# A change to a kernel

A Trainium2 kernel in Tile. Each change is traced through the code before it is run; then its result is given, and at the end why.

## The inputs

From the reference program:

~~~python
D_MODEL = 1024
BATCH = 1
SEQ = 512
DEPTH = 1
DEC_BATCH = 1
DEC_SEQ = 64
PAST_LEN = 512
CHUNK = 64
Q_BLOCK = 128
MIX_WIDTH = D_MODEL
RET_WIDTH = MIX_WIDTH // 2
DIFF_WIDTH = MIX_WIDTH - RET_WIDTH
RET_HEADS = 4
RET_DK = RET_WIDTH // RET_HEADS
RET_DV = RET_WIDTH // RET_HEADS
DIFF_HEADS = 4
DIFF_DV = DIFF_WIDTH // DIFF_HEADS
DIFF_DK = DIFF_DV // 2
ROT_DIM = DIFF_DK // 4
ROPE_THETA = 500000.0
RET_THETA = 10000.0
D_FF = 2816
EPS = 1e-6
IN_SPLITS = [RET_WIDTH, 2 * RET_WIDTH, 3 * RET_WIDTH, 4 * RET_WIDTH,
             4 * RET_WIDTH + DIFF_WIDTH, 4 * RET_WIDTH + 2 * DIFF_WIDTH]
IN_COLS = 4 * RET_WIDTH + 3 * DIFF_WIDTH
kernel_name = "hybrid_retention_diffattn_macaron_stream_step"
_drawn_inputs = setup_inputs
def setup_inputs(seed: int = 0) -> dict:
    key = jax.random.key(seed)
    ks = iter(jax.random.split(key, 32))
    def nrm(shape, scale):
        return jax.random.normal(next(ks), shape, jnp.float32) * scale
    def gain(shape):
        return 1.0 + nrm(shape, 0.05)
    return {
        'x_prompt': nrm((BATCH, SEQ, D_MODEL), 1.0),
        'x_sample': nrm((DEC_BATCH, DEC_SEQ, D_MODEL), 1.0),
        'state_ret': nrm((DEPTH, DEC_BATCH, RET_HEADS, RET_DK, RET_DV), 1.0),
        'cache_diff_k': nrm((DEPTH, DEC_BATCH, PAST_LEN, DIFF_HEADS, 2, DIFF_DK), 1.0),
        'cache_diff_v': nrm((DEPTH, DEC_BATCH, PAST_LEN, DIFF_HEADS, DIFF_DV), 1.0),
        'ffn1_pre_g': gain((DEPTH, D_MODEL)),
        'ffn1_w_gate': nrm((DEPTH, D_MODEL, D_FF), D_MODEL ** -0.5),
        'ffn1_w_up': nrm((DEPTH, D_MODEL, D_FF), D_MODEL ** -0.5),
        'ffn1_w_down': nrm((DEPTH, D_FF, D_MODEL), D_FF ** -0.5),
        'ffn1_post_g': gain((DEPTH, D_MODEL)),
        'mix_pre_g': gain((DEPTH, D_MODEL)),
        'w_in': nrm((DEPTH, D_MODEL, IN_COLS), D_MODEL ** -0.5),
        'ret_norm_g': gain((DEPTH, RET_HEADS, RET_DV)),
        'diff_lq1': nrm((DEPTH, DIFF_DK), 0.1),
        'diff_lk1': nrm((DEPTH, DIFF_DK), 0.1),
        'diff_lq2': nrm((DEPTH, DIFF_DK), 0.1),
        'diff_lk2': nrm((DEPTH, DIFF_DK), 0.1),
        'diff_norm_g': gain((DEPTH, DIFF_DV)),
        'w_out': nrm((DEPTH, MIX_WIDTH, D_MODEL), MIX_WIDTH ** -0.5),
        'mix_post_g': gain((DEPTH, D_MODEL)),
        'ffn2_pre_g': gain((DEPTH, D_MODEL)),
        'ffn2_w_gate': nrm((DEPTH, D_MODEL, D_FF), D_MODEL ** -0.5),
        'ffn2_w_up': nrm((DEPTH, D_MODEL, D_FF), D_MODEL ** -0.5),
        'ffn2_w_down': nrm((DEPTH, D_FF, D_MODEL), D_FF ** -0.5),
        'ffn2_post_g': gain((DEPTH, D_MODEL)),
    }
def setup_inputs(seed=0):
    import zlib
    import numpy as np
    out = dict(_drawn_inputs(seed))
    spreads = {}
    factors = {'ret_norm_g': 2.711,
     'diff_lk1': 2.703,
     'ffn2_post_g': 3.602,
     'diff_lq2': 2.791,
     'diff_lk2': 3.87,
     'diff_norm_g': 3.012}
    for name, (base, spread) in spreads.items():
        noise = np.random.default_rng([zlib.crc32(name.encode()), seed]).standard_normal(out[name].shape)
        drawn = base * np.exp(spread * noise) if base else spread * noise
        out[name] = jnp.asarray(drawn.astype(out[name].dtype))
    for name, factor in factors.items():
        out[name] = (out[name] * factor).astype(out[name].dtype)
    return out
~~~

## The kernel

This version passes the check below. Parts that the changes do not touch are left out, as marked.

~~~python
import math
from contextlib import ExitStack
import numpy as np
import concourse.bacc as bacc
import concourse.bass as bass
import concourse.tile as tile
from concourse import mybir
from concourse.bass_utils import run_bass_kernel_spmd
F32 = mybir.dt.float32
F32R = mybir.dt.float32r
AF = mybir.ActivationFunctionType
ALU = mybir.AluOpType
AX = mybir.AxisListType
P = 128
D = 1024
KT = D // P
TP, TS = 512, 64
T = TP + TS
HOFF = (0, 256)
# ... lines 20 to 26 stand in the diff
BIG, IN_FFN = 16, 4
EPS = 1e-6
LAM_INIT = 0.8 - 0.6 * math.exp(-0.3 * 0)
DK = 128
RSCALE = DK ** -0.5
MASKED = -1e30
# ... lines 33 to 39 stand in the diff
QK_BUFS = 5
WARM = 11
V_PS = (("vd", 0),)
N2 = 7
def pair_shuffle(step, rows):
    return [(i ^ step) if i < rows else i for i in range(32)]
NB = (((0, 0, 128), (1, 128, 128)), ((2, 0, 128), (3, 128, 128), (4, 256, 64)))
class Weights:
    LOADS = {"P1": (0,), "P5": (0, 1, 2), "P6": (0, 1, 2), "P3": (0, 1, 2, 3)}
    def __init__(self, nc, raw_pool, w_pool):
        self.nc, self.raw, self.pool, self.raw2 = nc, raw_pool, w_pool, None
        self.parts, self.src, self.loaded, self.done = [], [], [], []
    def add(self, ap, nk, both=False):
        first = len(self.parts)
        for k in range(0, nk, RK):
            self.parts.append(("plain", len(self.src)))
            self.src.append((ap[:, k:min(k + RK, nk), :], both and len(self.src) % 3 > 0))
        return list(range(first, len(self.parts)))
    def unit(self, ap):
        return {"ap": ap, "load": {}}
    def add_fast(self, unit, name):
        for b in self.LOADS.get(name, ()):
            if b not in unit["load"]:
                unit["load"][b] = len(self.src)
                self.src.append((unit["ap"][b], b in (1, 2)))
        self.parts.append((name, unit))
        return [len(self.parts) - 1]
    def load(self, raw=None):
        ap, second = self.src[len(self.loaded)]
        if raw is None:
            raw = self.raw2.tile([P, 512], F32, tag="raw2", name="raw2") if second else \
                self.raw.tile([P, 512], F32, tag="raw", name="raw")
        size = ap.shape[1] * ap.shape[2]
        self.nc.sync.dma_start(out=raw[:, :size].rearrange("p (k c) -> p k c", k=ap.shape[1]), in_=ap)
        self.loaded.append(raw)
    def ensure(self, upto, ahead=RAW_BUFS):
        while len(self.done) <= min(upto, len(self.parts) - 1):
            self.part(ahead)
    def part(self, ahead=RAW_BUFS):
        nc = self.nc
        kind, what = self.parts[len(self.done)]
        last = what if kind == "plain" else max(what["load"][b] for b in self.LOADS.get(kind, (0,)))
        while len(self.loaded) < min(last + ahead, len(self.src)) or len(self.loaded) <= last:
            self.load()
        then = None
        if kind == "plain":
            ap = self.src[what][0]
            raw = self.loaded[what][:, :ap.shape[1] * ap.shape[2]]
        else:
            block = {b: self.loaded[i] for b, i in what["load"].items() if i < len(self.loaded)}
            tt = nc.vector.tensor_tensor
            if kind == "P5":
                what["sum"] = self.raw2.tile([P, 512], F32, tag="raw2", name="wsum")
                tt(what["sum"], block[1], block[2], ALU.add)
            elif kind == "P6":
                tt(what["sum"], what["sum"], block[0], ALU.subtract)
                then = lambda: tt(block[1], block[0], block[1], ALU.subtract)
            elif kind == "P3":
                tt(what["sum"], block[3], what["sum"], ALU.subtract)
            raw = {"P1": block.get(0), "P7": block.get(1), "P4": block.get(2), "P2": block.get(3)}.get(kind)
            if raw is None:
                raw = what["sum"]
        hi = self.pool.tile([P, 512], F32R, tag="whi", name="whi")
        lo = self.pool.tile([P, 512], F32R, tag="wlo", name="wlo")
        n = raw.shape[1]
        nc.scalar.copy(hi[:, :n], raw)
        nc.vector.tensor_tensor(lo[:, :n], raw, hi[:, :n].bitcast(F32), ALU.subtract)
        if then:
            then()
        self.done.append((hi, lo))
    def get(self, i):
        return [t.rearrange("p (k c) -> p k c", k=RK) for t in self.done[i]]
    def kts(self, i):
        return self.src[self.parts[i][1]][0].shape[1]
    def get_fast(self, i):
        return [t.rearrange("p (k c) -> p k c", k=4) for t in self.done[i]]
class Tagged:
    def __init__(self, pool, bufs):
        self.pool, self.bufs = pool, bufs
    def tile(self, shape, dtype, tag, name):
        return self.pool.tile(shape, dtype, tag=tag, name=name, bufs=self.bufs)
class Layer:
    IN_ORDER = [("vd", 0), ("qd", 0), ("kd", 0), ("qd", 1), ("kd", 1), ("vd", 1), ("kr", 0), ("qr", 0), ("vr", 0),
                ("kr", 1), ("qr", 1), ("vr", 1), ("gr", 0), ("gr", 1)]
    def __init__(self, nc, tc, ctx, io):
        self.nc, self.tc, self.io = nc, tc, io
        pool = lambda name, bufs=1, **k: ctx.enter_context(tc.tile_pool(name=name, bufs=bufs, **k))
        self.const = pool("const")
        self.bigs = pool("big", BIG)
        self.rp = pool("rp", 2)
        self.n2 = pool("n2", N2)
        self.w = Weights(nc, pool("raw", RAW_BUFS), pool("w", W_BUFS))
        self.pm = pool("pm", 2, space=bass.MemoryType.PSUM)
        self.ps = pool("ps", 4, space=bass.MemoryType.PSUM)
        self.spill = pool("spill", 1, space=bass.MemoryType.DRAM).tile([P, KT, T], F32, name="xspill")
        self.turn = 0
        self.bg, self.count = [], 0
        self.edges, self.r_pre, self.natural = [], [None, None], False
        self.rnat = [self.const.tile([P, 3], F32, name=f"rnat{i}") for i in range(2)]
    def big(self, name, dtype=F32):
        return self.bigs.tile([P, 2, T], dtype, tag="b", name=name)
    def cut(self, t, half):
        return t[:, :, HOFF[half]:HOFF[half] + HN[half]]
    def pair_tmp(self, half, name, n=None):
        t = self.n2.tile([P, 2, HN[1]], F32, tag="n2", name=name)
        return t[:, :, :n or HN[half]]
    def ps1(self, name):
        return self.ps.tile([P, 512], F32, tag="ps", name=name)
    def split(self, hi, lo, src):
        self.nc.scalar.copy(hi, src)
        self.nc.vector.tensor_tensor(lo, src, hi.bitcast(F32), ALU.subtract)
    def newton(self, out, v, y):
        nc = self.nc
        nc.vector.tensor_tensor(out, y, y, ALU.mult)
        nc.vector.scalar_tensor_tensor(out, v, -0.5, out, ALU.mult, ALU.mult)
        nc.vector.scalar_tensor_tensor(out, out, 1.5, y, ALU.add, ALU.mult)
    def rsqrt(self, out, ssq, scale, tmps):
        nc = self.nc
        v, y = tmps
        m = ssq.shape[0]
        nc.scalar.activation(y, ssq, AF.Abs_reciprocal_sqrt, bias=self.eps[:m], scale=scale)
        nc.vector.tensor_scalar(v, ssq, scale, EPS, ALU.mult, ALU.add)
        self.newton(out, v, y)
    def square(self, acc, half, t, name):
        nc = self.nc
        sq = self.pair_tmp(half, f"sq_{name}")
        nc.scalar.activation(sq, t, AF.Square)
        if acc is None:
            return sq
        nc.vector.tensor_tensor(acc, acc, sq, ALU.add)
        return acc
    def inv_rms(self, half, acc, name, natural=None):
        nc, n = self.nc, HN[half]
        ps = self.ps1(f"ssq_{name}")
# ... lines 174 to 177 left out
        for i, a in enumerate(accs):
            nc.tensor.matmul(ps[:, :n], lhsT=self.ones, rhs=a, start=i == 0, stop=i == len(accs) - 1)
        if natural is not None:
# ... lines 181 to 183 left out
            for i, (b, off, m) in enumerate(blocks):
                for ai, a in enumerate(accs):
                    nc.tensor.matmul(pn[:m, i:i + 1], lhsT=a[:, off:off + m], rhs=self.ones[:, 0:1],
                                     start=ai == 0, stop=ai == len(accs) - 1)
            v = self.const.tile([P, cols], F32, name=f"natv{half}")
            y = self.const.tile([P, cols], F32, name=f"naty{half}")
            for c0, c1, m in ((0, 2, P), (2, 3, TS))[:1 + half]:
                self.rsqrt(out[:m, c0:c1], pn[:m, c0:c1], 1.0 / D, (v[:m, c0:c1], y[:m, c0:c1]))
        r = self.rp.tile([P, HN[1]], F32, tag=f"r{half}", name=f"r_{name}")[:, :n]
        vy = self.pair_tmp(half, "vy")
        self.rsqrt(r, ps[:, :n], 1.0 / D, (vy[:, 0, :], vy[:, 1, :]))
        return r
    def gain_of(self, g, j, kk):
        return self.gain[:, g, 2 * j + kk:2 * j + kk + 1]
    def pre_pair(self, half, j, g, h):
        nc = self.nc
        if j == len(h):
            h.append((self.big("hhi", F32R), self.big("hlo", F32R)))
        hi, lo = (self.cut(t, half) for t in h[j])
        x = self.x[half][j]
        for kk in range(2):
            gs = self.gain_of(g, j, kk)
            self.last_hi = nc.scalar.activation(hi[:, kk, :], x[:, kk, :], AF.Copy, scale=gs)
            nc.vector.scalar_tensor_tensor(lo[:, kk, :], x[:, kk, :], gs, hi[:, kk, :].bitcast(F32),
                                           ALU.mult, ALU.subtract)
# ... lines 209 to 211 left out
    def reload_x(self, src):
        tiles = [self.big(f"x{j}") for j in range(4)]
        for j, t in enumerate(tiles):
            self.nc.gpsimd.dma_start(out=t, in_=src[:, 2 * j:2 * j + 2, :])
        self.set_x(tiles)
    def pre_rms(self, half, name, natural=None):
# ... lines 218 to 221 left out
    def late_rms(self, half):
        if self.r_pre[half] is None and self.first_hi:
# ... lines 224 to 226 left out
        elif self.r_pre[half] is None:
            self.r_pre[half] = self.pre_rms(half, "pre", (self.rnat[half], NB[half]) if self.natural else None)
    def sublayer_out(self, y, acc, half, j, g):
        t = y[half][j]
        if j == 3 and g == 5:
            last = self.pair_tmp(half, "sq_last")
            for kk in range(2):
                self.nc.scalar.activation(last[:, kk, :], t[:, kk, :], AF.Square)
                if kk == 0:
# ... lines 236 to 241 left out
        for kk in range(2):
            self.nc.scalar.activation(t[:, kk, :], t[:, kk, :], AF.Copy, scale=self.gain_of(g, j, kk))
    def boundary(self, half, y, acc, pre_g, after):
        nc, n = self.nc, HN[half]
# ... lines 246 to 249 left out
        for j in range(4):
            x, t = self.x[half][j], y[half][j]
            nc.vector.tensor_tensor(t, t, r, ALU.mult)
            if pre_g is None and j == 3:
                for kk in range(2):
                    nc.vector.tensor_tensor(x[:, kk, :], x[:, kk, :], t[:, kk, :], ALU.add)
            else:
                nc.vector.tensor_tensor(x, x, t, ALU.add)
            if pre_g is None:
                for kk in range(2):
                    (nc.sync, nc.scalar)[kk].dma_start(out=self.io[f"y{half}"][:, 2 * j + kk, :], in_=x[:, kk, :])
            else:
                self.pre_pair(half, j, pre_g, h)
                if half == 1 and pre_g == 2:
                    if j % 2 == 0:
                        self.hs.append(self.n2.tile([P, 4, 2, TS], F32R, tag="n2", name="hs"))
                    for part in range(2):
                        nc.scalar.copy(self.hs[j // 2][:, 2 * (j % 2):2 * (j % 2) + 2, part, :], h[j][part][:, :, TP:])
# ... lines 268 to 272 left out
    def turn_x(self, out):
        for b in range(2):
            for c in range(2):
# ... lines 276 to 280 left out
                self.nc.scalar.copy(out[b][:, c, :], ps)
    def turn_y(self, y, yn, j, kks=(0, 1)):
        for kk in kks:
            for b in range(2):
                kt = 2 * j + kk
                self.nc.tensor.transpose(yn[b][:, kt // 4, kt % 4 * P:(kt % 4 + 1) * P],
                                         y[j][:, kk, b * P:(b + 1) * P], self.ident)
# ... lines 288 to 290 left out
    def finish_natural(self, y, accs, x):
# ... lines 292 to 296 left out
        for b in range(2):
            for i, a in enumerate(accs):
                nc.tensor.matmul(pn[:, b:b + 1], lhsT=a[:, b * P:(b + 1) * P], rhs=self.ones[:, 0:1],
                                 start=i == 0, stop=i == len(accs) - 1)
        self.turn_y(y, yn, 3, (1,))
        r, v, t = (self.const.tile([P, 2], F32, name=f"last{i}") for i in range(3))
# ... lines 303 to 308 left out
    def start_boundary(self, half, *args):
        g = self.boundary(half, *args)
        middle = half == 1 and args[2] is not None
# ... lines 312 to 314 left out
        self.edges.append(g)
# ... lines 316 to 339 left out
    def product(self, pieces, half, rhs, rotate=False, columns=False, between=None):
        nc, n = self.nc, HN[half]
        self.turn = (self.turn + 1) % 3
        if columns or rotate and self.turn == 0:
            banks = [self.ps1("pa"), self.ps1("pb")]
            outs = [b[:, :n] for b in banks]
            parts = [(c, outs[c]) for c in range(2)]
        else:
            ps = self.pm.tile([P, 2, 512], F32, tag="pm", name="pm")
            outs = [ps[:, c, :n] for c in range(2)]
            parts = [(slice(0, 2), ps[:, :, :n])]
        kts = [(i, k) for i in pieces for k in range(self.w.kts(i))]
        for cols in ((0,), (1,)) if columns else ((0, 1),):
            if cols == (1,) and between:
                between()
            for kt, (i, k) in enumerate(kts):
                hi, lo = self.w.get(i)
                rh, rl = rhs(kt)
                for c in cols:
                    cs = slice(c * P, (c + 1) * P)
                    nc.tensor.matmul(outs[c], lhsT=hi[:, k, cs], rhs=rh, start=kt == 0, stop=False)
                    nc.tensor.matmul(outs[c], lhsT=hi[:, k, cs], rhs=rl, start=False, stop=False)
                    nc.tensor.matmul(outs[c], lhsT=lo[:, k, cs], rhs=rh, start=False, stop=kt == len(kts) - 1)
                self.pump(3 * len(cols))
        return parts
    def h_parts(self, h, half):
        s = slice(HOFF[half], HOFF[half] + HN[half])
        return lambda kt: [t[:, kt % 2, s] for t in h[kt // 2]]
    def halves(self, chunks, first, last, swap=False):
        nch = len(chunks)
        order, c = [], 0
        while c < nch:
            size = first if c == 0 else last if c >= nch - last else 1
            group = chunks[c:c + max(size, 1)]
            for half in (1, 0) if swap and c >= nch - last else (0, 1):
                order += [(parts, lambda fn=fn, half=half: fn(half), half) for parts, fn in group]
            c += len(group)
        return order
    def run(self, order, edges=True):
        second = False
        for i, (parts, fn, half) in enumerate(order):
# ... lines 381 to 383 left out
            self.w.ensure(parts[-1])
            self.w.ensure(parts[-1] + W_AHEAD)
# ... lines 386 to 390 left out
    def renorm(self, g, h, tb, temp):
        nc = self.nc
        X, r = self.X, self.r_pre
        front, back, mid = slice(0, HT), slice(HT, T), slice(HN[0], HT)
        def scale(half, pair):
            for j in (2 * pair, 2 * pair + 1):
                for kk in range(2):
                    t = self.x[half][j][:, kk, :]
                    nc.vector.scalar_tensor_tensor(t, t, self.gain_of(g, j, kk), r[half], ALU.mult, ALU.mult)
                yield
        def again(pair, s):
            for j in (2 * pair, 2 * pair + 1):
                hi, lo = h[j]
                self.split(hi[:, :, s], lo[:, :, s], X[j][:, :, s])
        def sums(i, out, a, b):
            for p in range(2):
                nc.vector.tensor_tensor(out[p], a[p], b[p], ALU.subtract)
                self.split(*(t[:, 2 * p:2 * p + 2, :] for t in tb[i]), out[p])
                yield
        at = lambda pair, s: [X[2 * pair + p][:, :, s] for p in range(2)]
        for half in range(2):
# ... lines 412 to 418 left out
        for pair in range(2):
            again(pair, slice(0, HN[0]))
# ... lines 421 to 424 left out
    def fast_unit(self, h, tb, done):
        nc = self.nc
        st = {}
        front, back = slice(0, HT), slice(HT, T)
# ... lines 429 to 432 left out
        def product(name, part, out, first, last):
            hi, lo = self.w.get_fast(part)
            for k in range(4):
                rh, rl = rhs[name](k)
                nc.tensor.matmul(out, lhsT=hi[:, k, :], rhs=rh, start=first and k == 0, stop=False, skip_group_check=True)
                nc.tensor.matmul(out, lhsT=hi[:, k, :], rhs=rl, start=False, stop=False, skip_group_check=True)
                nc.tensor.matmul(out, lhsT=lo[:, k, :], rhs=rh, start=False, stop=last and k == 3, skip_group_check=True)
        def step(name, part):
            tt = nc.vector.tensor_tensor
            if not st:
                st["e"] = self.pair_tmp(0, "e", HT)
            if name == "P1":
                st["A"] = self.ps1("A")[:, :HT]
                product(name, part, st["A"], True, False)
                nc.scalar.copy(st["e"][:, 0, :], st["A"])
            elif name == "P5":
                st["C"] = self.pm.tile([P, 2, 512], F32, tag="pm", name="C")[:, 0, :HT]
                product(name, part, st["C"], True, False)
                nc.scalar.copy(st["e"][:, 1, :], st["C"])
            elif name == "P6":
                product(name, part, st["A"], False, False)
                st["f"] = self.pair_tmp(0, "f", HT)
                nc.scalar.copy(st["f"][:, 0, :], st["A"])
            elif name == "P3":
                product(name, part, st["C"], False, True)
                st["g"] = self.n2.tile([P, T], F32, tag="n2", name="g")
                tt(st["g"][:, back], st["f"][:, 0, :], st["C"], ALU.add)
            elif name == "P7":
                product(name, part, st["A"], False, False)
                tt(st["f"][:, 1, :], st["e"][:, 1, :], st["A"], ALU.add)
            elif name == "P2":
                st["B"] = self.ps1("B")[:, :HT]
                product(name, part, st["B"], True, True)
                tt(st["g"][:, front], st["e"][:, 0, :], st["B"], ALU.add)
                nc.scalar.activation(st["g"], st["g"], AF.Silu)
            else:
                product(name, part, st["A"], False, True)
# ... lines 470 to 474 left out
    def fast_order(units):
        order = []
        for i, u in enumerate(units):
            before = [(units[i - 1], p) for p in ("P3", "P7", "P2", "P4")] if i else []
            now = [(u, p) for p in ("P1", "P5", "P6", "P7", "P3", "P2", "P4")]
            if not i:
                order += now[:3]
            else:
                order += [now[0], before[0], now[1], before[1], now[2], before[2], before[3]]
        return order + (now[3:] if units else [])
    def ffn_weights(self, f):
        io, w = self.io, self.w
        plan, m = [], 0
        for gi, nk in enumerate(GROUPS):
            units = list(range(m, m + nk))
            plain = [u for u in units if u < PLAIN]
            plan += [("plain", u, w.add(io[f"w{f}gu"][u], KT)) for u in plain]
            fast = {u: w.unit(io[f"w{f}gs"][u - PLAIN]) for u in units if u >= PLAIN}
            plan += [(p, u, w.add_fast(fast[u], p)) for u, p in self.fast_order(list(fast))]
            plan += [("down", (gi, j), w.add(io[f"w{f}d{gi}"][j], nk, True)) for j in range(4)]
            m += nk
        return plan
    def ffn(self, f, h, pre_g, post_g, next_g):
# ... lines 498 to 501 left out
        after, act, ys = [], {}, []
        first = [sum(GROUPS[:gi]) for gi in range(len(GROUPS))]
        with tc.tile_pool(name=f"ffn{f}", bufs=1) as fp:
            self.w.raw2 = Tagged(fp, RAW2_BUFS)
            tb = []
            def make_tb():
                for i in range(4):
# ... lines 509 to 512 left out
                    tb.append(pair)
            def a_tile():
                return fp.tile([P, 2, T], F32R, tag="a", name="a", bufs=max(GROUPS))
            def gate_up(m):
                def fn(half):
                    parts = self.product(plan_parts[m], half, self.h_parts(h, half), True)
                    late.append((m, half, parts))
# ... lines 520 to 523 left out
            def gated(m, half, parts):
                n = HN[half]
                self.late_rms(half)
                t = self.pair_tmp(half, "gu")
                for c, ps in parts:
# ... lines 529 to 535 left out
                self.split(a[:, 0, :], a[:, 1, :], t[:, 1, :])
            def fast(m):
                def done(g):
                    a = act[m] = a_tile()
                    self.split(a[:, 0, :], a[:, 1, :], g)
                return self.fast_unit(h, tb, done)
            def down(gi, j, parts_):
                def fn(half):
                    final = next_g is None and gi == len(GROUPS) - 1
                    s = slice(HOFF[half], HOFF[half] + HN[half])
                    parts = self.product(parts_, half, lambda kt: [act[first[gi] + kt][:, p, s] for p in range(2)], True,
                                         final and j == 3,
                                         (lambda: self.start_natural(y[0])) if final and not half else None)
                    if gi == 0 and len(ys) == j:
                        ys.append(self.big("y"))
# ... lines 551 to 553 left out
                    for c, ps in parts:
                        if gi == 0:
                            nc.scalar.copy(t[:, c, :], ps)
                        else:
                            nc.vector.tensor_tensor(t[:, c, :], t[:, c, :], ps, ALU.add)
                    if gi == len(GROUPS) - 1:
                        self.sublayer_out(y, acc, half, j, post_g)
                        if j == 3 and final and half == 0:
                            self.finish_natural(y[0], acc[0], xn)
                        elif j == 3:
                            self.start_boundary(half, y, acc, next_g, after)
# ... lines 565 to 570 left out
            plan_parts = {what: parts for kind, what, parts in plan if kind == "plain"}
            order, later, steps, units = [], [], None, {}
            chunks = [(parts, gate_up(m)) for m, parts in plan_parts.items()]
            order += self.halves(chunks, FIRST, 0)
            n_plain = len(order)
            for kind, what, parts in plan:
                if kind == "plain":
                    continue
                if kind == "down":
                    later.append((parts, down(*what, parts)))
                    if what[1] == 3:
                        final = what[0] == len(GROUPS) - 1
                        order += self.halves(later, 4 if final else 1, 4 if final else 0, final and next_g is None)
                        later = []
                    continue
                if what not in units:
                    units[what] = fast(what)
                order.append((parts, lambda step=units[what], p=kind, i=parts[0]: step(p, i), None))
            renorm = []
            def step_renorm(n):
                for _ in range(n):
                    if renorm:
                        try:
                            next(renorm[0])
                        except StopIteration:
                            renorm.pop()
            def start_renorm():
                make_tb()
                renorm.append(self.renorm(pre_g, h, tb, fp.tile([P, 4, HT], F32, tag="a", name="sums", bufs=max(GROUPS))))
# ... lines 600 to 607 left out
            last = max(i for i, o in enumerate(order) if o[2] is None)
            at(last, lambda: self.reload_x(self.spill if f else self.io["x"]))
            if next_g is None:
                at(last + 1, natural_x)
            self.run(order, next_g is not None)
            self.todo = {}
        return after
    def mixer(self, h, post_g, next_g):
# ... lines 616 to 620 left out
        after, ys = [], []
        with ExitStack() as ctx:
            pool = lambda name, bufs=1: ctx.enter_context(tc.tile_pool(name=name, bufs=bufs))
            rt, qkp, vp, pp, atp, cp, op = (
                pool("rt"), pool("qk", QK_BUFS), pool("vp"), pool("pp", 3), pool("atp", 1), pool("cp"), pool("op"))
            rope = {}
            q, k, v, gate = {}, {}, {}, {}
            def tables(kind, half):
                n = HN[half]
# ... lines 630 to 633 left out
            def qk_tile(half, name, dtype=F32):
                return qkp.tile([P, 2, HN[half]], dtype, tag=f"q{half}", name=name)
            def rotate(ps, kind, half):
                n = HN[half]
                t = rope[kind, half]
                a, b = (self.pair_tmp(half, nm) for nm in ("ra", "rb"))
# ... lines 640 to 644 left out
            def project(name, c, half):
                n = HN[half]
# ... lines 647 to 661 left out
                for kk in range(2):
                    (q if name[0] == "q" else k)[kind, 2 * c + kk, half] = t[:, kk, :]
                if name == "kd":
                    nc.gpsimd.dma_start(out=io["k_out"][:, 2 * c:2 * c + 2, HOFF[half]:HOFF[half] + n], in_=t)
            def natural(name, c, half):
                kind = name[-1]
                pieces = self.w_in[name, c]
                hp = self.h_parts(h, half)
                for first in range(0, len(NB[half]), 2):
# ... lines 671 to 675 left out
                    if len(blocks) == 1:
                        sample(name, c, pieces, ps)
                        continue
                    for bi, (b, off, m) in enumerate(blocks):
                        kt = 0
                        o = ps[:m, bi, :256]
                        for i in pieces:
                            whi, wlo = self.w.get(i)
                            for kx in range(RK):
# ... lines 685 to 693 left out
                    for bi, (b, off, m) in enumerate(blocks):
                        nc.scalar.activation(t[:m, bi, :], ps[:m, bi, :256], AF.Copy,
                                             scale=self.rnat[half][:m, first + bi:first + bi + 1])
                        for kk in range(2):
                            v[kind, 2 * c + kk, b] = t[:m, bi, kk * P:(kk + 1) * P]
# ... lines 699 to 701 left out
            def sample(name, c, pieces, ps):
                kts = [(i, k) for i in pieces for k in range(RK)]
                for kt, (i, k) in enumerate(kts):
                    for part in range(2):
                        nc.tensor.matmul(ps[:, 0, :256], lhsT=self.hs[kt // 4][:, kt % 4].rearrange("p s t -> p (s t)"),
                                         rhs=self.w.get(i)[part][:, k, :], start=kt == 0 and part == 0,
                                         stop=kt == KT - 1 and part == 1)
                    self.pump(2)
                t = vp.tile([P, 256], F32, tag="v1", name=name, bufs=2)
                nc.scalar.copy(t[:TS, :], ps[TS:P, 0, :256])
                nc.vector.tensor_tensor(t[:TS, :], ps[:TS, 0, :256], t[:TS, :], ALU.add)
                nc.scalar.activation(t[:TS, :], t[:TS, :], AF.Copy, scale=self.rnat[1][:TS, 2:3])
                for kk in range(2):
                    v[name[-1], 2 * c + kk, 4] = t[:TS, kk * P:(kk + 1) * P]
                if name == "vd":
                    nc.gpsimd.dma_start(out=io["v_out"][TP:, c * 256:(c + 1) * 256], in_=t[:TS, :])
            def o_tiles(shared):
                if shared:
                    return [qk_tile(i, "o") for i in range(2)]
                return [op.tile([P, 2, HN[i]], F32, tag=f"o{i}", name="o") for i in range(2)]
            def finish(kind, pair, halves=(0, 1)):
                o = held[kind, pair]
                for half in halves:
                    n = HN[half]
                    sq, vv, yy = (self.pair_tmp(half, "f" + s) for s in ("sq", "v", "y"))
                    of = o[half]
                    nc.scalar.activation(sq, of, AF.Square)
                    yield
                    for kk in range(2):
                        ps = self.ps1("oss")
                        nc.tensor.matmul(ps[:, :n], lhsT=self.ones, rhs=sq[:, kk, :], start=True, stop=True)
                        nc.vector.tensor_scalar(vv[:, kk, :], ps[:, :n], 1.0 / P, EPS, ALU.mult, ALU.add)
                    nc.scalar.activation(yy, vv, AF.Abs_reciprocal_sqrt)
                    self.newton(sq, vv, yy)
                    if kind == "d":
                        nc.vector.scalar_tensor_tensor(sq, of, self.dg, sq, ALU.mult, ALU.mult)
                    else:
                        for kk in range(2):
                            nc.vector.scalar_tensor_tensor(sq[:, kk, :], of[:, kk, :],
                                                           self.rg[:, 2 * pair + kk:2 * pair + kk + 1], sq[:, kk, :],
                                                           ALU.mult, ALU.mult)
                        nc.vector.tensor_tensor(sq, sq, gate[pair, half], ALU.mult)
                    if (kind, pair) == ("r", 0):
                        hi, lo = qk_tile(half, "mhi", F32R), qk_tile(half, "mlo", F32R)
                    else:
                        if (kind, pair) not in mixed:
                            mixed[kind, pair] = (self.big("mhi", F32R), self.big("mlo", F32R))
                        hi, lo = (self.cut(t, half) for t in mixed[kind, pair])
                    self.split(hi, lo, sq)
                    mix[kind, pair, half] = (hi, lo)
# ... lines 752 to 766 left out
            def diff_items(hd, o):
                st = {}
                def prompt(qt):
                    half, qi = divmod(qt, 2)
                    nk = P * (qt + 1)
                    def score():
# ... lines 773 to 781 left out
                        for kh in range(half + 1):
                            kn = min(nk - 256 * kh, 256)
# ... lines 784 to 787 left out
                        for c, ps in enumerate(scores):
                            nc.vector.memset(ps[0:64, nk - 64:nk], MASKED)
                            nc.vector.tensor_reduce(mx[:, c:c + 1], ps[:, :nk], AX.X, ALU.max)
                            nc.vector.tensor_scalar(mx[:, c:c + 1], mx[:, c:c + 1], -0.125, None, ALU.mult)
                            pt = pp.tile([P, T], F32, tag="p", name="p")
                            nc.scalar.activation(pt[:, :nk], ps[:, :nk], AF.Exp, bias=mx[:, c:c + 1], scale=0.125,
                                                 accum_out=zz[:, c:c + 1])
                            p.append(pt)
                        nc.vector.reciprocal(rz, zz)
                        nc.vector.tensor_tensor(rz[:, 1:2], rz[:, 1:2], self.neglam, ALU.mult)
                        nc.vector.tensor_scalar(p[0][:, :nk], p[0][:, :nk], rz[:, 0:1], None, ALU.mult)
                        nc.vector.scalar_tensor_tensor(p[0][:, :nk], p[1][:, :nk], rz[:, 1:2], p[0][:, :nk],
                                                       ALU.mult, ALU.add)
                        st["p", qt] = p[0]
                    def transpose():
# ... lines 803 to 806 left out
                        at = st["at", qt] = atp.tile([P, 512], F32, tag="at", name="at")
                        nc.scalar.copy(at[:, :nk], tp[:, :nk])
                    def value():
                        if qi == 0:
                            st["av", half] = self.ps1("av")
                        av = st["av", half]
                        for kb in range(qt + 1):
                            nc.tensor.matmul(av[:, qi * P:(qi + 1) * P], lhsT=v["d", hd, kb],
                                             rhs=st["at", qt][:, kb * P:(kb + 1) * P], start=kb == 0, stop=kb == qt)
                        if qt == 1:
                            nc.scalar.copy(o[0][:, hd % 2, :], av[:, :256])
                    return score, None, transpose, value
                def sample():
                    def score():
                        mx, zz, rz = small(2, "mx"), small(2, "zz"), small(2, "rz")
                        pt = st["p", 4] = pp.tile([P, T], F32, tag="p", name="ps")
# ... lines 823 to 828 left out
                        for c, (rhs, n) in enumerate(((st["kc"], 512), (k["d", hd, 1][:, 256:320], 64))):
# ... lines 830 to 832 left out
                            pss.append((ps, n))
# ... lines 834 to 845 left out
                    def transpose():
                        tp = self.ps1("tps")
                        at = st["at", 4] = atp.tile([P, 512], F32, tag="at", name="ats")
# ... lines 849 to 852 left out
                        nc.scalar.copy(at[:, :256], tp[:, :256])
                        nc.scalar.copy(at[:TS, 256:320], tp[:TS, 256:320])
                    def value():
                        av = st["av", 1]
                        for kb in range(5):
                            m = P if kb < 4 else TS
                            lv = st["vc"][:, kb, :] if kb < 4 else v["d", hd, 4]
                            nc.tensor.matmul(av[:, 256:320], lhsT=lv, rhs=st["at", 4][:m, kb * 64:kb * 64 + 64],
                                             start=kb == 0, stop=kb == 4)
                        nc.scalar.copy(o[1][:, hd % 2, :], av[:, :320])
                    return score, None, transpose, value
                return [prompt(0), prompt(1), prompt(2), prompt(3), sample()]
            def ret_items(hd, o):
                st = {}
                kblk = lambda kb: k["r", hd, kb // 2][:, (kb % 2) * P:(kb % 2) * P + P]
                vv = lambda b: v["r", hd, b]
                def prompt(kb):
                    half, ki = divmod(kb, 2)
                    n = 256 - ki * P
                    def score():
# ... lines 873 to 884 left out
                        s = st["s", kb] = pp.tile([P, T], F32, tag="p", name="sd")
# ... lines 886 to 888 left out
                    def value():
                        s = st["s", kb]
                        if kb == 0:
                            st["av"] = [self.ps1("avA"), self.ps1("avB")]
                        if kb == 2:
                            nc.tensor.matmul(st["av"][1][:, :256], lhsT=st["s1"], rhs=s[:, 256:512], start=True, stop=False)
                        nc.tensor.matmul(st["av"][half][:, ki * P:256], lhsT=vv(kb), rhs=s[:, :n],
                                         start=kb == 0, stop=kb in (1, 3))
                        if kb == 1:
                            centre_in(0)
                    return score, value
                def centre_in(half):
                    raw = st["raw", half] = pp.tile([P, T], F32, tag="p", name="raw")
                    nc.scalar.copy(raw[:, :HN[half]], st["av"][half][:, :HN[half]])
                def centre(half):
                    n = HN[half]
                    pc = self.ps1("cent")
                    nc.tensor.matmul(pc[:, :n], lhsT=self.cent, rhs=st["raw", half][:, :n], start=True, stop=True)
                    nc.scalar.copy(o[half][:, hd % 2, :], pc[:, :n])
                def sample():
                    def score():
                        ps = self.ps1("rss")
                        nc.tensor.matmul(ps[:TS, :TS], lhsT=k["r", hd, 1][:, 256:320], rhs=q["r", hd, 1][:, 256:320],
                                         start=True, stop=True)
                        s = st["ss"] = op.tile([P, TS], F32, tag="e", name="sds")
                        nc.vector.tensor_tensor(s[:TS, :], ps[:TS, :TS], st["dm"][:TS, :TS], ALU.mult)
                        nc.vector.tensor_tensor(st["qs"], q["r", hd, 1][:, 256:320], st["qs"], ALU.mult)
                    def value():
                        av = st["av"][1]
                        nc.tensor.matmul(av[:, 256:320], lhsT=vv(4), rhs=st["ss"][:TS, :], start=True, stop=False)
                        nc.tensor.matmul(av[:, 256:320], lhsT=st["s0"], rhs=st["qs"], start=False, stop=True)
# ... lines 920 to 922 left out
                def state_p(first):
                    def turn():
                        kn = st["kn", first] = pp.tile([P, T], F32, tag="p", name="kn")
# ... lines 926 to 931 left out
                    def state():
                        ps = self.ps1("st")
                        for i in range(2):
                            nc.tensor.matmul(ps[:, :P], lhsT=st["kn", first][:, i * P:(i + 1) * P], rhs=vv(first + i),
                                             start=i == 0, stop=i == 1)
                        so = mat("so")
                        if first == 0:
                            nc.scalar.copy(so, ps[:, :P])
# ... lines 940 to 944 left out
                def state_s():
# ... lines 946 to 950 left out
                    def state():
                        ps = self.ps1("sts")
                        nc.tensor.matmul(ps[:, :P], lhsT=st["kns"][:TS, :], rhs=vv(4), start=True, stop=True)
# ... lines 954 to 959 left out
            def out_proj(j):
                def fn(half):
                    def rhs(kt):
                        kind, hd = ("d", kt) if kt < 4 else ("r", kt - 4)
                        hi, lo = mix[kind, hd // 2, half]
                        return hi[:, hd % 2, :], lo[:, hd % 2, :]
                    parts = self.product(self.w_out[j], half, rhs, True)
                    if len(ys) == j:
                        ys.append(self.big("ym"))
                    y[half][j] = self.cut(ys[j], half)
                    for c, ps in parts:
                        nc.scalar.copy(y[half][j][:, c, :], ps)
                    self.sublayer_out(y, acc, half, j, post_g)
                    if j == 3:
                        self.start_boundary(half, y, acc, next_g, after)
# ... lines 975 to 984 left out
            def proj(name, c):
                def fn(half):
# ... lines 987 to 991 left out
                    if name == "gr" and c == 1:
                        self.drain()
                        self.bg.append(finish("r", 1, (half,)))
# ... lines 995 to 998 left out
            self.run(self.halves(chunks, FIRST, LAST_MIX))
        return after
    def build(self):
# ... lines 1002 to 1007 left out
        self.plan.append(self.ffn_weights(1))
        c = lambda shape, name: self.const.tile(shape, F32, name=name)
# ... lines 1010 to 1023 left out
        for j in range(4):
            self.w.load(None if j < RAW_BUFS else spare())
            load_x(0, j)()
        self.ones = c([P, P], "ones")
        nc.vector.memset(self.ones, 1.0)
        warm = self.ps1("warm")
        for j in range(WARM):
            nc.tensor.matmul(warm[:, :P], lhsT=self.ones, rhs=self.ones, start=True, stop=True)
        h = []
        for j in range(4):
            self.w.part(0)
# ... lines 1035 to 1045 left out
        h = self.ffn(0, h, 0, 1, 2)
        h = self.mixer(h, 3, 4)
        self.ffn(1, h, 4, 5, None)
        self.edge_steps(100)
    def constants(self):
        nc, io = self.nc, self.io
        c = lambda shape, name: self.const.tile(shape, F32, name=name)
        cst = c([P, 3, P], "cst")
        nc.sync.dma_start(out=cst, in_=io["consts"])
        self.ident, self.cent = cst[:, 0, :], cst[:, 1, :]
        self.twoI = cst[:, 2, 0:64]
        self.kdec = cst[:, 2, 64:84].rearrange("p (h b) -> p h b", b=5)
        hg = c([P, 5], "hg")
        nc.sync.dma_start(out=hg, in_=io["hgain"])
        self.rg = hg[:, 0:4]
        self.dg = c([P, 1], "dg")
        nc.vector.tensor_scalar(self.dg, hg[:, 4:5], 1.0 - LAM_INIT, None, ALU.mult)
        for g in (1, 5):
            nc.vector.tensor_scalar(self.gain[:, g, :], self.gain[:, g, :], 0.5, None, ALU.mult)
        lam = self.pair_tmp(0, "lam")[:, 0, :].rearrange("p (i d) -> p i d", i=4)
        nc.sync.dma_start(out=lam, in_=io["lam"])
        nc.vector.tensor_tensor(lam[:, 0:2, :], lam[:, 0:2, :], lam[:, 2:4, :], ALU.mult)
# ... lines 1068 to 1071 left out
        nc.vector.tensor_tensor(self.neglam, ls[:, 1:2], ls[:, 0:1], ALU.subtract)
# ... lines 1073 to 1081 left out
def tables():
    f = np.float32
    pos = np.arange(T).astype(f)
    cd, sd = np.ones((P, T), f), np.zeros((P, T), f)
    inv = np.power(np.float64(500000.0), (-np.arange(8, dtype=f) * f(2.0 / 16)).astype(np.float64)).astype(f)
# ... lines 1087 to 1091 left out
    inv = np.power(np.float64(10000.0), (-np.arange(64, dtype=f) * f(2.0 / 128)).astype(np.float64)).astype(f)
# ... lines 1093 to 1115 left out
def arrays_of(inp):
# ... lines 1117 to 1119 left out
    xt = x.T.reshape(KT, P, T).transpose(1, 0, 2)
    a["x"] = c(xt)
    def cols(w, ncol=256):
        k = w.shape[0] // P
        return w.reshape(k, P, w.shape[1] // ncol, ncol).transpose(2, 1, 0, 3)
    for f in range(2):
        g, u = (inp[f"ffn{f + 1}_w_{n}"][0] for n in ("gate", "up"))
        g, u = cols(g, P), cols(u, P)
        a[f"w{f}gu"] = c(np.concatenate([g, u], 3)[:PLAIN])
        a[f"w{f}gs"] = c(np.stack([g[PLAIN:, :, :4], u[PLAIN:, :, :4], u[PLAIN:, :, 4:], g[PLAIN:, :, 4:]], 1))
        d = inp[f"ffn{f + 1}_w_down"][0]
        k0 = 0
        for gi, nk in enumerate(GROUPS):
            a[f"w{f}d{gi}"] = c(cols(d[k0 * P:(k0 + nk) * P]))
            k0 += nk
# ... lines 1135 to 1139 left out
    for name, ch in Layer.IN_ORDER:
# ... lines 1141 to 1143 left out
        win.append(cols(blk)[0])
# ... lines 1145 to 1149 left out
    a["hgain"] = c(np.concatenate([inp["ret_norm_g"][0], inp["diff_norm_g"]], 0).T)
# ... lines 1151 to 1157 left out
OUTS = {"y0": (2, P, 2, 512), "y1": (P, KT, 320), "k_out": (P, 4, T), "v_out": (T, 512), "state_p": (4, P, P),
        "state_s": (4, P, P)}
def kernel(**inputs):
# ... lines 1161 to 1163 left out
    for name, a in arrays.items():
        io[name] = nc.dram_tensor("in_" + name, a.shape, mybir.dt.from_np(a.dtype), kind="ExternalInput").ap()
    for name, shape in OUTS.items():
        io[name] = nc.dram_tensor("out_" + name, shape, F32, kind="ExternalOutput").ap()
# ... lines 1168 to 1172 left out
    kd = o["k_out"].transpose(2, 1, 0).reshape(T, 4, 2, 64)
    vd = o["v_out"].reshape(T, 4, P)
# ... lines 1175 to 1179 left out
~~~

## The check

Each version is built for the chip and then run in the instruction-level simulator with its race detector on. The run must end, and the outputs must be finite and agree with the reference within bounds. A version can fail by a data race, a semaphore race, a deadlock, NaN or inf, wrong values, a read of memory that it has not written, or a refusal by the build. The simulator fills memory that was never written with NaN and refuses most reads of bytes that still belong to an earlier tile. Tile gives a tile its slot at its first write; tiles of one tag take their slots in the order in which the code first writes them, while other ready work may be reordered; a deadlock over slots is found when the kernel is built. The race detector takes semaphore waits and drains, with what follows from them, as order. Queue order serves between TensorE's matmuls and transposes, except in the row-tile case below; on another engine it does not order a compute instruction's write after an earlier compute instruction's read, whatever the distance. It also counts as data races, when nothing orders them, two engines on one PSUM bank and 32-partition quadrant, reads included; two matmuls from different row tiles of one tiling mode into one bank and quadrant; and two Pool instructions in which different Q7 cores both read or both write the same 16 partitions, the cores being counted from each operand's start partition. A wait on an engine's compute instruction covers its earlier compute instructions. Most reads of SBUF or PSUM bytes last written under another tensor's name are refused, padding included.

## Change 1, to the kernel above

~~~diff
--- before.py
+++ after.py
@@ -20,7 +20,7 @@
 HN = (256, 320)
 DFF = 2816
 MT = DFF // P
-GROUPS = (3, 4, 5, 5, 5)
+GROUPS = (3, 6, 6, 3, 4)
 PLAIN = 3
 RENORM_STEPS = 3
 HT = T // 2
@@ -33,7 +33,7 @@
 W_AHEAD = 6
 W_BUFS = 12
 RK = 2
-RAW_BUFS, RAW2_BUFS = 3, 7
+RAW_BUFS, RAW2_BUFS = 3, 5
 FIRST, LAST_FFN, LAST_MIX = 3, 4, 3
 PUMP = 18
 B_NOW = {2: 2, 4: 0}
~~~

### Trace

1. The diff, hunk by hunk.
   - `GROUPS` goes from (3, 4, 5, 5, 5) to (3, 6, 6, 3, 4). It touches `w{f}d{gi}` shapes, the down pieces, the fast units per group, the `len(self.src) % 3` choice in `add`, and tag "a" with `bufs=max(GROUPS)`, 5 to 6.
   - `RAW2_BUFS` goes from 7 to 5. It touches tag "raw2" in the `ffn{f}` pool, which holds blocks 1 and 2, `wsum` and some down pieces.

2. Do the groups still cover the work? 3+6+6+3+4 = 22 and `MT` = 2816/128 = 22. `arrays_of` cuts `d[k0 * P:(k0 + nk) * P]` with the same tuple, so group 3 runs rows 15..17 and group 4 rows 18..21. Closed.

3. Do odd pieces stay in bounds? nk=6 gives 3 pieces, nk=4 gives 2, and nk=3 gives k-counts 2 and 1. `kts` reads `shape[1]`, so the last piece of nk=3 uses k=0 only, from columns 0..255 that `hi[:, :n]` wrote. Closed.

4. Tag "a": each tile is 2·576·4 = 4608 bytes, and `sums` is 4·288·4 = 4608. Group 1 holds six act tiles until its downs. Six slots hold them once group 0's three tiles and `sums` are released, and group 0's downs precede group 1's fast steps in `order`. No cycle appears there. Space changes by +4608 − 2·2048 = +512 bytes per partition; the total cannot be formed, since const and `tb` lines are left out.

5. Pool "w": 12 slots each of whi and wlo. The final downs hold 4·2 = 8 pieces; a middle down holds 3 plus 6 ahead = 9. Both fit.

6. Tag "raw2" with five slots: does a middle cycle fit? For unit i, `fast_order` gives P1(i), P3(i-1), P5(i), P7(i-1), P6(i), P2(i-1), P4(i-1). Source order is b0(i), b3(i-1), b1(i), b2(i). `part` loads through index last+2. P1(i) therefore loads b1(i), and P3(i-1) loads b2(i). Live then: b1(i-1), b2(i-1), ws(i-1), b1(i), b2(i), which is five. P3(i-1)'s copy and subtract are the last reads of ws(i-1), freeing one slot. P5(i) loads b0(i+1) and b3(i), both of tag "raw", then writes ws(i) into the freed slot. It closes with nothing to spare, taking any free slot as usable.

7. The last unit l of a group differs. After b2(l) the sources are b3(l), from the trailing P3(l), and then the first down piece d0. P5(l) has last = b2(l), so `while len(self.loaded) < min(last + ahead, ...)` loads b3(l) and d0. That loop stands before `what["sum"] = self.raw2.tile(...)`. Is d0 in raw2? `both and len(self.src) % 3 > 0` decides.

8. Source counts for the first FFN. Parts are consumed in list order and this FFN runs first, so its sources start at 0. Plain: 3·4 = 12. Group 0 downs: 4·2 = 8, reaching 20. Group 1: six units of four blocks, 24, so d0 has index 44, and 44 % 3 = 2: raw2. In the old version group 1 gave 20+16 = 36, remainder 0, tag "raw"; and there were seven slots anyway. The new groups 2, 3 and 4 put d0 at 80, 104 and 128, all remainder 2.

9. P5 of unit 8, the last of group 1. Slots before it: b1(7), b2(7), ws(7), b1(8), b2(8). P3(7) frees ws(7). d0 is the next raw2 tile first written in code order, so it takes that slot. Then ws(8) needs a slot while b1(7), b2(7), b1(8), b2(8) and d0 hold all five.

10. Can one be released without ws(8)? b1(7) ends at P7(7), b2(7) at P4(7); b1(8) and b2(8) end at P7(8) and P4(8); d0 ends at its own part. All of these are later parts, each writing its own `whi` by `nc.scalar.copy(hi[:, :n], raw)`. Tiles of one tag are first written in code order, and P5(8)'s `whi` comes before P7(7)'s. P5(8)'s `whi` copies `wsum`, which is ws(8). So ws(8) waits for P7(7), and P7(7) waits for P5(8)'s `whi`, which waits for ws(8). Reordering other ready work does not break it.

11. Could d0 be postponed until after ws(8)? Both are tag "raw2" and d0's DMA is written first in the code, so no. The cycle is fixed.

12. Weighing. The slot cycle at the end of group 1 in the first FFN is certain on every schedule and is met while building. The 512-byte growth is a small possible refusal that the printed lines do not decide. Values and shapes closed in steps 2 and 3. The forecast is a deadlock over "raw2" slots, found by the build.

Verdict before the run: it deadlocks (chance of passing: 4 in 100).

### Result

The version deadlocked.

~~~text
DeadlockException: Deadlock detected!
Tile x0_4642 (needed by I-4646, InstDMACopy from kernel.py::215) is waiting for a slot of tag 'b' of pool 'big' (bufs=16); all of that tag's slots are held by hhi_122, hhi_132, hhi_142, hhi_152, hlo_123, hlo_133, hlo_143, hlo_153, tb_509, tb_510, tb_511, tb_512, y_744, y_802, y_856, y_936.
Tile raw_1624 (needed by I-1625, InstDMACopy from kernel.py::73) is waiting for a slot of tag 'raw' (without tag= or offset=, a tile's tag is its name) of pool 'raw' (bufs=3); all of that tag's slots are held by raw_1361, raw_1363, raw_1504.
Tile wsum_1508 (needed by I-1509, InstTensorTensor from kernel.py::93) is waiting for a slot of tag 'raw2' of pool 'ffn0' (bufs=5); all of that tag's slots are held by raw2_1320, raw2_1340, raw2_1463, raw2_1483, raw2_1506.
If the tiles on a line above must be live at the same time, raise bufs= for their tag or give some of them another tag.
  line 1168, in kernel: with tile.TileContext(nc) as tc, ExitStack() as ctx:
~~~

## Trying a fix

Steps 7 to 11 found it: `wsum_1508` is ws(8), and raw2_1320, 1340, 1463, 1483 and 1506 are b1(7), b2(7), b1(8), b2(8) and d0. Moving every down block's first piece to "raw" also covers indices 80, 104 and 128.

~~~diff
--- before.py
+++ after.py
@@ -54,5 +54,5 @@
         for k in range(0, nk, RK):
             self.parts.append(("plain", len(self.src)))
-            self.src.append((ap[:, k:min(k + RK, nk), :], both and len(self.src) % 3 > 0))
+            self.src.append((ap[:, k:min(k + RK, nk), :], both and k > 0))
         return list(range(first, len(self.parts)))
     def unit(self, ap):
~~~

P5 of a group's last unit now loads only b3 and d0, both of tag "raw"; d0 can wait until P6 releases b0. The slot of ws(7) then goes to ws(8), whatever the source index. Five slots and both new groups stay. The "x0" and "raw" lines likely follow from the stall. The main risk is the 512-byte growth against a total with left-out parts; the altered down-piece alternation is a smaller one. Chance of passing: 84 in 100.

The patched version passed the check.

The run confirms that the build ends and the outputs pass, so the 512 extra bytes fit; the patched version was not run on a chip. The patch cures the fault for the check. It gives up the old spread of down pieces: in groups of three or four tiles half now use the three "raw" slots. A sixth "raw2" slot is another place to mend, untried. The pass does not show where the "x0" wait came from.

## Why change 1 failed

The rule that decides is the stated one, that tiles of one tag are first written in the order in which the code writes them: `while len(self.loaded) < min(last + ahead, ...)` stands before the `wsum` tile, so a look-ahead load of the same tag takes its slot first. Before the change seven slots left room, and group 1's d0 stood at 36, remainder 0, in `raw`.

On a chip. The build stops while the instructions are being ordered, so no program exists and nothing reaches a chip.

The trace in hindsight. The forecast was right and so was its cause: steps 7 to 11 decided it, and the message bears them out.

Step 5 is false in "Both fit": it adds "6 ahead" for the middle downs but not for the final ones. The first FFN's final downs ask for 8 + 6 = 14 `whi` tiles against 12 slots. The last ones merely wait, and the patched version passes with the same counts.

Step 8's "its sources start at 0" rests on left-out lines; the message fits it. Step 4 left the space total open; the patched version has the same buffer counts and builds. The message's "x0" and "raw" lines were not predicted; they likely wait behind the stuck work.

To carry over. When slots of a rotating tag are cut or group sizes change, recount the live tiles at the end of each group, including look-ahead loads written before a temporary of the same tag. Recompute any index modulo that picks the tag.
